# A change to a kernel

A Trainium2 kernel in raw Bass. Each change is traced through the code before it is run; then its result is given, and at the end why.

## The inputs

From the reference program:

~~~python
D_MODEL = 1024
BATCH = 1
SEQ = 512
DEPTH = 1
D_MIX = D_MODEL
N_GROUPS = 4
GROUP_W = D_MIX // N_GROUPS
A_HEADS = 4
A_QK_DIM = GROUP_W // A_HEADS // 2
A_V_DIM = 2 * A_QK_DIM
B_HEADS = 4
B_HEAD_DIM = GROUP_W // B_HEADS
MOBA_BLOCK = 256
MOBA_TOPK = 3
C_HEADS = 4
C_V_DIM = GROUP_W // C_HEADS
C_K_DIM = C_V_DIM // 2
GLA_RANK = 16
GLA_TAU = 16.0
GLA_CHUNK = 64
D_WIDTH = GROUP_W
D_BLOCKS = 4
D_BLOCK_DIM = D_WIDTH // D_BLOCKS
CONV_W = 4
LRU_C = 8.0
N_EXPERTS = 32
TOP_K = 4
D_FF = D_MODEL
SWIGLU_ALPHA = 1.702
SWIGLU_LIMIT = 7.0
MOE_BLOCK = 128
Q_BLOCK = 128
EPS = 1e-6
A_Q = A_HEADS * 2 * A_QK_DIM
A_K = A_HEADS * 2 * A_QK_DIM
A_V = A_HEADS * A_V_DIM
B_Q = GROUP_W
B_K = GROUP_W
B_V = GROUP_W
C_Q = C_HEADS * C_K_DIM
C_K = C_HEADS * C_K_DIM
C_V = C_HEADS * C_V_DIM
C_G = GLA_RANK
C_R = C_HEADS * C_V_DIM
D_X = D_WIDTH
D_G = D_WIDTH
D_IN = A_Q + A_K + A_V + B_Q + B_K + B_V + C_Q + C_K + C_V + C_G + C_R + D_X + D_G
DEPTH_2 = 2
NSA_HEADS = 8
N_SELECT = 16
def setup_inputs(seed=0):
    out = dict(first_inputs(seed))
    for name, value in second_inputs(seed + 1).items():
        if name != "x":
            out[name + "_2"] = value
    return out
def setup_inputs(seed=0):
    import zlib
    import numpy as np
    out = dict(_drawn_inputs(seed))
    spreads = {}
    factors = {'a_q_gain': 6.613,
     'a_k_gain': 6.739,
     'a_lam_q1': 2.844,
     'a_lam_k1': 4.531,
     'a_lam_q2': 200.0,
     'b_q_gain': 8.0,
     'b_k_gain': 8.0,
     'c_b_g': 6.244,
     'c_out_gain': 6.771,
     'd_b_a': 8.0,
     'd_b_x': 8.0,
     'router_b': 4.732,
     'exp_b_up': 8.0,
     'exp_b_down': 8.0,
     'cmp_pos_k_2': 7.894,
     'mla_q_norm_2': 8.0,
     'mla_kv_norm_2': 3.315,
     'nsa_out_norm_2': 4.198,
     'mla_out_norm_2': 4.234,
     'mlp_norm_2': 2.885}
    for name, (base, spread) in spreads.items():
        noise = np.random.default_rng([zlib.crc32(name.encode()), seed]).standard_normal(out[name].shape)
        drawn = base * np.exp(spread * noise) if base else spread * noise
        out[name] = __import__('jax').numpy.asarray(drawn.astype(out[name].dtype))
    for name, factor in factors.items():
        out[name] = (out[name] * factor).astype(out[name].dtype)
    return out
~~~

## The kernel

This version passes the check below. Parts that the changes do not touch are left out, as marked.

~~~python
import math
from contextlib import ExitStack, contextmanager
import numpy as np
import concourse.bass as bass
from concourse import mybir
F32 = mybir.dt.float32
BF16 = mybir.dt.bfloat16
F32R = mybir.dt.float32r
I32 = mybir.dt.int32
U32 = mybir.dt.uint32
ALU = mybir.AluOpType
ACT = mybir.ActivationFunctionType
X = mybir.AxisListType.X
P = 128
S = 512
# ... lines 16 to 20 left out
COL = 512
# ... lines 22 to 24 left out
A_HEADS, A_DK, A_DV = 4, 32, 64
B_HEADS, B_DK = 4, 64
# ... lines 27 to 52 left out
    def __init__(self, mm, m, n, evac, eng, chunk=None, finish=None, needs=None):
        self.mm, self.m, self.n, self.evac, self.eng, self.chunk = mm, m, n, evac, eng, chunk
# ... lines 55 to 62 left out
        self.engine, self.sem, self.n = engine, sem, 0
# ... lines 64 to 67 left out
def host_constants():
# ... lines 69 to 72 left out
    out["ident"] = np.eye(P, dtype=f32)
# ... lines 74 to 163 left out
def split_gemm_stage(k, name, jobs, banks=8, last_key=None, norm=None, room=None, beside=None, ready=None, wave=1, turns=0, tails=None, halved=None, loads=None):
# ... lines 165 to 174 left out
    with ExitStack() as ctx:
# ... lines 176 to 179 left out
        bank = [ctx.enter_context(nc.psum_tensor(f"{name}_bank{i}", [P, COL], F32)) for i in range(banks)]
# ... lines 181 to 305 left out
        def _(act):
            def split(c):
# ... lines 308 to 311 left out
                for _, at in pieces(c):
                    nc.scalar.activation(halves.hi[:, at], w[:, at], ACT.Copy).then_inc(hi_made, 1)
# ... lines 314 to 322 left out
def copy_to(k, dst, scale=None, bias=None):
    nc = k.nc
    def evac(e, chain, psum):
        src = psum if dst.shape == psum.shape else psum
        if e == "act":
            if scale is None and bias is None:
                return nc.scalar.activation(dst, src, ACT.Copy)
# ... lines 330 to 341 left out
def split_transpose_stage(k, name, blocks, ready):
    nc = k.nc
    with ExitStack() as ctx:
        turned, hi_made, lo_made = (nc.alloc_semaphore(f"{name}_{s}") for s in ("turned", "hi_made", "lo_made"))
        bank = [ctx.enter_context(nc.psum_tensor(f"{name}_bank{i}", [P, COL], F32)) for i in range(8)]
# ... lines 347 to 349 left out
        def _(pe):
            for n, (src, _, _) in enumerate(blocks):
                for t in range(NT):
                    tr = nc.tensor.transpose(bank[n][:, t * P:(t + 1) * P], src[t], k.ident[:])
                tr.then_inc(turned, 1)
        @block.scalar
        def _(act):
            for n, (src, dst, factor) in enumerate(sources):
                if n >= len(ready):
                    act.wait_ge(turned, n - len(ready) + 1)
                nc.scalar.activation(dst.hi, src, ACT.Copy, scale=factor).then_inc(hi_made, 1)
# ... lines 361 to 365 left out
class NormTurn:
    def __init__(self, k, name, parts, dst, ctx, bank, room):
        self.k, self.parts, self.dst, self.bank = k, parts, dst, bank
# ... lines 369 to 373 left out
        self.squared, self.rooted, self.inverted, self.spread = (
            nc.alloc_semaphore(f"{name}_{s}") for s in ("squared", "rooted", "inverted", "spread"))
        self.turned, self.whole, self.hi_made, self.lo_made = (
            nc.alloc_semaphore(f"{name}_{s}") for s in ("turned", "whole", "hi_made", "lo_made"))
# ... lines 378 to 400 left out
    def vector_diagonals(self, dve):
        k, nc = self.k, self.k.nc
        for n in range(len(self.rows)):
            dve.wait_ge(self.rooted, n + 1)
            nc.vector.reciprocal(self.inv[:, n:n + 1], self.rms[:, n:n + 1]).then_inc(self.inverted, 1)
            dve.wait_ge(self.inverted, n + 1)
            nc.vector.tensor_scalar(self.diagonal[n], k.ident[:], self.inv[:, n:n + 1], None, ALU.mult).then_inc(self.spread, 1)
# ... lines 408 to 416 left out
    def scalar_halves(self, act):
        nc = self.k.nc
        for j in range(ND):
# ... lines 420 to 426 left out
            else:
                nc.scalar.activation(self.dst.hi[:, j, :], self.bank[j][:], ACT.Copy, scale=scale).then_inc(self.hi_made, 1)
# ... lines 429 to 441 left out
class TileNorm:
    def __init__(self, k, name, ctx, xn, dst, bank, evac_done=None, rank=None, first=None, halves_ahead=False, junk=None, x_loaded=None, gain_loaded=None):
        self.k, self.xn, self.dst, self.bank, self.evac_done, self.rank, self.first = k, xn, dst, bank, evac_done, rank, first
        self.halves_ahead, self.junk, self.x_loaded, self.gain_loaded = halves_ahead, junk, x_loaded, gain_loaded
        self.squared, self.rooted, self.inverted, self.scaled, self.turned, self.hi_made, self.lo_made = (
            k.nc.alloc_semaphore(f"{name}_{s}") for s in ("squared", "rooted", "inverted", "scaled", "turned", "hi_made", "lo_made"))
# ... lines 448 to 462 left out
    def scale(self, dve, t):
        k, nc = self.k, self.k.nc
        dve.wait_ge(self.rooted, t + 1)
        nc.vector.reciprocal(self.inv[:, t:t + 1], self.rms[:, t:t + 1]).then_inc(self.inverted, 1)
        dve.wait_ge(self.inverted, t + 1)
# ... lines 468 to 473 left out
    def turn(self, pe, t):
# ... lines 475 to 478 left out
        for j in range(ND):
            tr = nc.tensor.transpose(self.bank[2 * j // ND][:, j % (ND // 2) * P:(j % (ND // 2) + 1) * P],
                                     self.xn[t % len(self.xn)][:, j * P:(j + 1) * P], self.k.ident[:])
# ... lines 482 to 486 left out
    def hi(self, act, t):
        for h in range(2):
            hi, _, turned = self.half(t, h)
            act.wait_ge(self.turned, 2 * t + h + 1)
            self.k.nc.scalar.activation(hi, turned, ACT.Copy).then_inc(self.hi_made, 1)
# ... lines 492 to 542 left out
        self.hi(act, 1)
        self.square(act, 2)
        self.square(act, 3)
        self.hi(act, 2)
        self.hi(act, 3)
    def vector_halves(self, dve):
        self.lo(dve, 0)
        self.lo(dve, 1)
        self.scale(dve, 2)
        self.scale(dve, 3)
        self.lo(dve, 2)
        self.lo(dve, 3)
    def wait_block(self, pe, j):
        if j == 0:
            self.wait_tiles(pe, 1)
def norm_rows_stage(k, name, src, dst, gain, shift, store, hT=None, spill=None):
    nc = k.nc
    with ExitStack() as ctx:
        squared, rooted, inverted, gained, made = (nc.alloc_semaphore(f"{name}_{s}") for s in ("squared", "rooted", "inverted", "gained", "made"))
        turned, stored, spilled = (nc.alloc_semaphore(f"{name}_{s}") for s in ("turned", "stored", "spilled"))
        squares = ctx.enter_context(nc.sbuf_tensor(f"{name}_squares", [P, 2, D], BF16))
        ss, rms, inv = (ctx.enter_context(nc.sbuf_tensor(f"{name}_{s}", [P, NT], F32)) for s in ("ss", "rms", "inv"))
        bank = [ctx.enter_context(nc.psum_tensor(f"{name}_bank{i}", [P, COL], F32)) for i in range(ND)]
        block = ctx.enter_context(nc.Block())
        @block.sync
        def _(sp):
            if spill is not None:
                sp.dma_start(spill[0:S, :].rearrange("(t p) d -> p t d", p=P), src[:]).then_inc(spilled, 16)
            for t in range(NT):
                sp.wait_ge(made, t + 1)
                sp.dma_start(store[t * P:(t + 1) * P, :], dst[:, t, :]).then_inc(stored, 16)
            sp.wait_ge(stored, 16 * NT)
            if spill is not None:
                sp.wait_ge(spilled, 16)
        @block.scalar
        def _(act):
            for t in range(NT):
                if t >= 2:
                    act.wait_ge(squared, t - 1)
                nc.scalar.activation(squares[:, t % 2, :], src[:, t, :], ACT.Square, accum_out=ss[:, t:t + 1]).then_inc(squared, 1)
            act.wait_ge(squared, NT)
            nc.scalar.activation(rms[:], ss[:], ACT.Sqrt, bias=k.eps[:], scale=1.0 / D).then_inc(rooted, 1)
            for j in range(0, ND if hT is not None else 0, 2):
                act.wait_ge(turned, j + 1)
                nc.scalar.activation(hT[:, j, :], bank[j][:], ACT.Copy)
        @block.vector
        def _(dve):
            def shifted(t):
                dve.wait_ge(gained, t + 1)
                nc.vector.tensor_tensor(dst[:, t, :], dst[:, t, :], shift, ALU.add).then_inc(made, 1)
            dve.wait_ge(rooted, 1)
            nc.vector.reciprocal(inv[:], rms[:]).then_inc(inverted, 1)
            dve.wait_ge(inverted, 1)
            for t in range(NT):
                nc.vector.scalar_tensor_tensor(dst[:, t, :], src[:, t, :], inv[:, t:t + 1], gain, ALU.mult,
                                               ALU.mult).then_inc(made if shift is None else gained, 1)
                if shift is not None and t >= 1:
                    shifted(t - 1)
            if shift is not None:
                shifted(NT - 1)
            for j in range(1, ND if hT is not None else 0, 2):
                dve.wait_ge(turned, j + 1)
                nc.vector.tensor_copy(hT[:, j, :], bank[j][:])
        @block.tensor
        def _(pe):
            for t in range(NT if hT is not None else 0):
                pe.wait_ge(made, t + 1)
                for j in range(ND):
                    tr = nc.tensor.transpose(bank[j][:, t * P:(t + 1) * P], dst[:, t, j * P:(j + 1) * P], k.ident[:])
                    if t == NT - 1:
                        tr.then_inc(turned, 1)
def columns_of(src, c0, w):
    return [src[:, t, c0:c0 + w] for t in range(NT)]
def attention_stage(k, name, steps, last_key=None, beside=None):
    nc = k.nc
    maps, n_steps = 2, len(steps)
    with ExitStack() as ctx:
        def sem(s):
            return nc.alloc_semaphore(f"{name}_{s}")
        def sb(s, shape):
# ... lines 623 to 629 stand in the diff
        total = sb("total", [P, 4, maps])
        inv = sb("inv", [P, 4, maps])
        sc = [ctx.enter_context(nc.psum_tensor(f"{name}_s{b}", [P, maps, COL], F32)) for b in range(2)]
        tr = [ctx.enter_context(nc.psum_tensor(f"{name}_t{m}", [P, COL], F32)) for m in range(maps)]
        ov = [ctx.enter_context(nc.psum_tensor(f"{name}_o{b}", [P, COL], F32)) for b in range(2)]
        aside = beside and beside(ctx, out_taken)
        block = ctx.enter_context(nc.Block())
        def keys(n):
            return P * (steps[n].i + 1)
        @block.sync
        def _(sp):
            if last_key is not None:
                load_chunks(k, sp, last_key)
            if aside:
                aside.sync(sp)
        @block.tensor
        def _(pe):
            def scores(n):
                st, b, nk = steps[n], n % 2, keys(n)
                if n >= 2:
                    pe.wait_ge(exp_ready, maps * (n - 1))
                for m in range(maps):
                    nc.tensor.matmul(sc[b][:, m, 0:nk], st.q[m], st.k[m][:, 0:nk], start=True, stop=False)
                for m in range(maps):
                    mm = nc.tensor.matmul(sc[b][:, m, nk - P:nk], k.ident_half[:], k.causal_half[:], start=False, stop=True)
                mm.then_inc(scores_ready, 1)
            def turn(n):
                st, b = steps[n], n % 2
                for m in range(maps):
                    pe.wait_ge(exp_ready, maps * n + m + 1)
                    if n >= 1:
                        pe.wait_ge((taken_act, taken_dve)[m], n)
                    for j in range(st.i + 1):
                        t = nc.tensor.transpose(tr[m][:, j * P:(j + 1) * P], p[:, b, m, j * P:(j + 1) * P], k.ident[:])
                    t.then_inc(turned, 1)
# ... lines 665 to 686 stand in the diff
                b, nk = n % 2, keys(n)
                act.wait_ge(bias_ready, n + 1)
                if n >= 2:
                    act.wait_ge(turned, maps * (n - 1))
                if n >= 4:
                    act.wait_ge(inverted, n - 3)
                for m in range(maps):
                    nc.scalar.activation(p[:, b, m, 0:nk], sc[b][:, m, 0:nk], ACT.Exp, bias=neg[:, b, m:m + 1],
                                         accum_out=total[:, n % 4, m:m + 1]).then_inc(exp_ready, 1)
            def take(n):
                b, nk = n % 2, keys(n)
                if n >= 2:
# ... lines 699 to 704 stand in the diff
            for n in range(n_steps):
                if n + 1 < n_steps:
# ... lines 707 to 712 stand in the diff
        def _(dve):
            chain = Chain(dve, step_dve)
            def maxima(n):
                b, nk = n % 2, keys(n)
                dve.wait_ge(scores_ready, n + 1)
                if n >= 2:
                    dve.wait_ge(exp_ready, maps * (n - 1))
                nc.vector.tensor_reduce(neg[:, b, :], sc[b][:, :, 0:nk], X, ALU.max, negate=True).then_inc(bias_ready, 1)
            def take(n):
                b, nk = n % 2, keys(n)
                if n >= 2:
                    dve.wait_ge(values_ready, n - 1)
                dve.wait_ge(turned, maps * n + 2)
                nc.vector.tensor_copy(pt[:, b, 1, 0:nk], tr[1][:, 0:nk]).then_inc(taken_dve, 1)
            def inverses(n):
                st, c = steps[n], n % 4
                dve.wait_ge(exp_ready, maps * (n + 1))
                if n >= 4:
                    dve.wait_ge(out_taken, n - 3)
                nc.vector.reciprocal(inv[:, c, :], total[:, c, :]).then_inc(inverted, 1)
                dve.wait_ge(inverted, n + 1)
# ... lines 734 to 740 stand in the diff
            take(0)
            for n in range(n_steps):
                if n + 2 < n_steps:
                    maxima(n + 2)
# ... lines 745 to 753 stand in the diff
        self.k, self.mod_rows, self.mod_dram, self.out_taken, self.made = k, mod_rows, mod_dram, out_taken, made
        self.v = tok[:, :, OUT_A:OUT_A + 256].rearrange("p t (h w) -> p t h w", w=A_DV)
        self.squared, self.summed, self.rooted, self.inverted = (nc.alloc_semaphore(f"head_norm_{s}") for s in ("squared", "summed", "rooted", "inverted"))
        self.rows_stored, self.rows_spread = nc.alloc_semaphore("mod_rows_stored"), nc.alloc_semaphore("mod_rows_spread")
        self.sq = ctx.enter_context(nc.sbuf_tensor("head_norm_sq", [P, NT, A_HEADS, A_DV], F32))
        self.ss, self.rms, self.inv = (ctx.enter_context(nc.sbuf_tensor(f"head_norm_{s}", [P, NT, A_HEADS], F32)) for s in ("ss", "rms", "inv"))
    def sync(self, sp):
        sp.dma_start(self.mod_dram.rearrange("(i q n) -> q i n", q=PARTS, n=COL // PARTS), self.mod_rows[0:P:BR]).then_inc(self.rows_stored, 16)
        sp.wait_ge(self.rows_stored, 16)
        for i in (0, 3):
            sp.dma_start(self.k.mod[:, i, :], row(self.mod_dram[i * D:(i + 1) * D])).then_inc(self.rows_spread, 16)
        for i in range(2):
            sp.dma_start(self.k.mod_cols[:, i, :], column(self.mod_dram[(i + 1) * D:(i + 2) * D]), allow_slow_non_contiguous=True).then_inc(self.rows_spread, 16)
        sp.wait_ge(self.rows_spread, 64)
    def scalar(self, act, n):
        nc = self.k.nc
        if n == self.made:
            act.wait_ge(self.out_taken, self.made)
            nc.scalar.activation(self.sq[:], self.v, ACT.Square).then_inc(self.squared, 1)
        if n == self.made + 1:
            act.wait_ge(self.summed, 1)
            nc.scalar.activation(self.rms[:], self.ss[:], ACT.Sqrt, bias=self.k.eps[:], scale=1.0 / A_DV).then_inc(self.rooted, 1)
    def vector(self, dve, n):
        k, nc = self.k, self.k.nc
        if n == self.made - 2:
            dve.wait_ge(self.rows_spread, 64)
            nc.vector.scalar_tensor_tensor(k.mod_cols[:, 1, :], k.mod_cols[:, 1, :], 1.0, k.norm2[:], ALU.add, ALU.mult)
        if n == self.made + 1:
            dve.wait_ge(self.squared, 1)
            nc.vector.tensor_reduce(self.ss[:], self.sq[:], X, ALU.add).then_inc(self.summed, 1)
        if n == self.made + 2:
            dve.wait_ge(self.rooted, 1)
            nc.vector.reciprocal(self.inv[:], self.rms[:]).then_inc(self.inverted, 1)
            dve.wait_ge(self.inverted, 1)
            nc.vector.tensor_tensor(self.v, self.v, self.inv[:].unsqueeze(3).to_broadcast([P, NT, A_HEADS, A_DV]), ALU.mult)
def both_heads(k, dst):
    dst = dst.rearrange("p (m d) -> p m d", m=2)
    def out(chain, psum, inv):
        return k.nc.vector.tensor_tensor(dst, psum, inv.unsqueeze(2).to_broadcast(list(dst.shape)), ALU.mult)
    return out
def turned_x(tok):
    return [tok[:, j // 2, D + j % 2 * S:D + j % 2 * S + S] for j in range(ND)]
def opening_stage(k, a, tok, glow, dxg):
    nc = k.nc
    chunks, width = FIRST_MOD, COL // PARTS
    first_group = k.n_groups
    for n in range(chunks):
        k.last_group[k.chunk_no[("ada", n)]] = first_group + n + 1
    k.n_groups += chunks
    with ExitStack() as ctx:
        def sb(s, shape):
            return ctx.enter_context(nc.sbuf_tensor(f"open_{s}", shape, F32))
        def sem(s):
            return nc.alloc_semaphore(f"open_{s}")
        cond = k.cond
        c_col = sb("c_col", [P, ND])
        ss, rms, inv = (sb(s, [P, NT]) for s in ("ss", "rms", "inv"))
        cond_rows = glow[:, 0:ND * BR].rearrange("p (k n) -> p k n", n=BR)
        ada_b = tok[0:1, 0:2, 0:D]
        squares = tok[:, 2, 0:D // 2].bitcast(BF16)
        mod_rows = tok[:, 3, 0:chunks * width].rearrange("p (n c) -> p n c", c=width)
        xn = dxg[:].rearrange("p (b a) s -> p b (a s)", b=2)
        y = tok[:, :, D:].rearrange("p a (b s) -> p a b s", b=2)
        made, c_loaded, b_loaded, ident_loaded, x_loaded = sem("made"), sem("c_loaded"), sem("b_loaded"), sem("ident_loaded"), [sem(f"x_loaded{t}") for t in range(NT)]
        norm_loaded = sem("norm_loaded")
        activated, spread = sem("activated"), sem("spread")
        squared, rooted, inverted, scaled, turned, taken = (sem(s) for s in ("squared", "rooted", "inverted", "scaled", "turned", "taken"))
        rows_taken, rows_turned, shifted = sem("rows_taken"), sem("rows_turned"), sem("shifted")
        hi_made, lo_made = sem("hi_made"), sem("lo_made")
        turn = [ctx.enter_context(nc.psum_tensor(f"open_turn{b}", [P, D], F32)) for b in range(2)]
        bank = [ctx.enter_context(nc.psum_tensor(f"open_mod{b}", [P, COL], F32)) for b in range(2)]
        column_bank = ctx.enter_context(nc.psum_tensor("open_columns", [P, COL], F32))
        (w0,), halves = chunk_view(k, ("in1", 0)), split_chunk(k, ("in1", 0))
        piece = [slice(ND * i // PIECES, ND * (i + 1) // PIECES) for i in range(PIECES)]
        block = ctx.enter_context(nc.Block())
        @block.sync
        def _(sp):
            sp.dma_start(c_col[:], column(a["c"][0]), allow_slow_non_contiguous=True).then_inc(c_loaded, 16)
            for t in range(NT):
                sp.dma_start(k.x[:, t, :], a["x"][0, t * P:(t + 1) * P, :]).then_inc(x_loaded[t], 16)
            load_chunks(k, sp, ("ada", SLOTS - 1))
        @block.tensor
        def _(pe):
            def turn_rows(t):
# ... lines 838 to 842 left out
                for j in range(ND):
                    tr = nc.tensor.transpose(turn[t % 2][:, j * P:(j + 1) * P], xn[:, t % 2, j * P:(j + 1) * P], k.ident[:])
# ... lines 845 to 863 left out
            def turn_mod(n):
                pe.wait_ge(rows_taken, n + 1)
                nc.tensor.transpose(column_bank[:, n * P:(n + 1) * P], mod_rows[:, n, :], k.ident[:]).then_inc(rows_turned, 1)
# ... lines 867 to 874 left out
        def _(act):
            act.dma_start(k.ident[:], a["const_ident"]).then_inc(ident_loaded, 16)
# ... lines 877 to 889 left out
            for t in range(NT):
                act.wait_ge(turned, t + 1)
                nc.scalar.activation(y[:, :, :, t * P:(t + 1) * P], turn[t % 2][:].rearrange("p (a b s) -> p a b s", b=2, s=P),
                                     ACT.Copy).then_inc(taken, 1)
            def take_rows(n):
                act.wait_ge(k.groups_done, first_group + n + 1)
                nc.scalar.activation(mod_rows[:, n, :], bank[n % 2][:, 0:width], ACT.Copy).then_inc(rows_taken, 1)
# ... lines 897 to 899 left out
            for at in piece:
                nc.scalar.activation(halves.hi[:, at], w0[:, at], ACT.Copy).then_inc(hi_made, 1)
            take_rows(chunks - 1)
        @block.vector
        def _(dve):
# ... lines 905 to 908 left out
            for t in range(NT):
                dve.wait_ge(rooted, t + 1)
                nc.vector.reciprocal(inv[:, t:t + 1], rms[:, t:t + 1]).then_inc(inverted, 1)
                dve.wait_ge(inverted, t + 1)
# ... lines 913 to 923 left out
class Modulated:
# ... lines 925 to 934 left out
    def scalar_halves(self, act):
        nc = self.k.nc
        for j in range(ND):
# ... lines 938 to 940 left out
            nc.scalar.activation(self.dst.hi[:, j, :], self.y[j], ACT.Copy).then_inc(self.hi_made, 1)
# ... lines 942 to 954 left out
class SmallLoads:
# ... lines 956 to 971 left out
    def vector(self, dve, n):
        k = self.k
        if n == 34:
            dve.wait_ge(self.loaded, 16 * self.count)
            k.nc.vector.tensor_copy(k.ident_half[:], k.ident[:])
# ... lines 977 to 986 left out
        mm = [(w[:, j, lo:lo + P], k.hT[:, j, :]) for j in range(ND)]
# ... lines 988 to 1002 left out
def mixing_stage(k, a, tok, fm, glow, dxg, qk, mod_rows):
# ... lines 1004 to 1012 left out
    heads = [(c0, w) for c0, w in ((0, A_DK), (256, A_DK), (768, B_DK), (1024, B_DK))]
    count = [NT * 256 // w for _, w in heads]
    at = [sum(count[:i]) for i in range(len(heads) + 1)]
    with ExitStack() as ctx:
        def sem(s):
            return nc.alloc_semaphore(f"mixing_{s}")
        def sb(s, shape, dt=F32):
            return ctx.enter_context(nc.sbuf_tensor(f"mixing_{s}", shape, dt))
# ... lines 1021 to 1034 left out
        bank = [ctx.enter_context(nc.psum_tensor(f"mixing_bank{i}", [P, COL], F32)) for i in range(8)]
# ... lines 1036 to 1054 left out
        turned, turn_taken, step_act, step_dve = sem("turned"), [sem("turn_taken_act"), sem("turn_taken_dve")], sem("step_act"), sem("step_dve")
# ... lines 1056 to 1058 left out
        def head_view(i):
            c0, w = heads[i]
            return tok[:, :, c0:c0 + 256].rearrange("p t (n w) -> p t n w", w=w)
        def square_view(i):
            return ksub[:, 2 + i % 2].rearrange("p n s -> p (n s)").rearrange("p (t n w) -> p t n w", t=NT, w=heads[i][1])
# ... lines 1064 to 1069 left out
        def _(pool):
# ... lines 1071 to 1091 left out
            pool.wait_ge(summed, len(heads))
            spread_tile(3)
        @block.tensor
        def _(pe):
# ... lines 1096 to 1128 left out
            def turn_keys(t):
# ... lines 1130 to 1133 left out
                nc.tensor.transpose(kt_bank[:, 0:P], kout[:, tile(t)], k.ident[:]).then_inc(kt_ready, 1)
# ... lines 1135 to 1162 left out
            def turn(n):
                c0 = heads[n // 2][0] + n % 2 * P
# ... lines 1165 to 1173 left out
                for t in range(NT):
                    tr = nc.tensor.transpose(turn_bank[n % 4][:, tile(t)], tok[:, t, c0:c0 + P], k.ident[:])
# ... lines 1176 to 1207 left out
        def _(act):
            chain = Chain(act, step_act)
            def take_mod(i):
                act.wait_ge(k.groups_done, first_group + i + 1)
                nc.scalar.activation(mod_rows[:, i, :], mod_bank[i % 2][:, 0:width], ACT.Copy).then_inc(mod_taken, 1)
# ... lines 1213 to 1224 left out
            def take_turned(n):
# ... lines 1226 to 1228 left out
                nc.scalar.activation(qk[:, n, :], turn_bank[n % 4][:], ACT.Copy, scale=k.gain_cols[:, n // 2:n // 2 + 1]).then_inc(turn_taken[0], 1)
# ... lines 1230 to 1274 left out
            act.wait_ge(summed, len(heads))
# ... lines 1276 to 1293 left out
        def _(dve):
            chain = Chain(dve, step_dve)
            def convolve(j):
                chain(nc.vector.tensor_scalar(xc[:, j, :], dxg[:, j, :], k.conv_w[:, CONV_W - 1, j:j + 1],
                                              k.conv_b[:, j:j + 1], ALU.mult, ALU.add))
                for back in range(1, CONV_W):
                    tap = nc.vector.scalar_tensor_tensor(xc[:, j, back:], dxg[:, j, :S - back], k.conv_w[:, CONV_W - 1 - back, j:j + 1],
                                                         xc[:, j, back:], ALU.mult, ALU.add)
                    if back < CONV_W - 1:
# ... lines 1303 to 1307 left out
            def normalize(i):
                shape = [P, NT, count[i] // NT, heads[i][1]]
# ... lines 1310 to 1399 left out
            dve.wait_ge(summed, len(heads))
# ... lines 1401 to 1560 left out
class Routing:
    first = 0
    def __init__(self, k, ctx, at, job_bank, bank, evac_done, rank, final, h2_dram, x_dram):
        self.k, self.bank, self.evac_done, self.rank, self.final, self.h2_dram, self.x_dram = k, bank, evac_done, rank, final, h2_dram, x_dram
        nc = k.nc
        def sem(s):
            return nc.alloc_semaphore(f"route_{s}")
        def sb(s, shape, dt=F32):
            return ctx.enter_context(nc.sbuf_tensor(f"route_{s}", shape, dt))
# ... lines 1570 to 1602 left out
        self.squared, self.rooted, self.inverted, self.scaled, self.turned, self.taken_act, self.taken_dve = (
            sem(s) for s in ("squared", "rooted", "inverted", "scaled", "turned", "taken_act", "taken_dve"))
# ... lines 1605 to 1609 left out
        self.step = sem("step")
# ... lines 1611 to 1620 left out
    def normalize(self, act, t):
        act.wait_ge(self.inverted, t + 1)
        self.k.nc.scalar.activation(self.xn[:, t, :], self.k.x[:, t, :], ACT.Copy, scale=self.inv[:, t:t + 1]).then_inc(self.scaled, 1)
        act.wait_ge(self.scaled, t + 1)
        act.dma_start(self.h2_dram[t * P:(t + 1) * P, :], self.xn[:, t, :]).then_inc(self.stored, 16)
    def take_first(self, act, t):
        act.wait_ge(self.turned, 2 * t + 1)
        self.k.nc.scalar.activation(self.hT[:, t % 2, 0:ND // 2, :], self.turn_bank[0][:].rearrange("p (j s) -> p j s", s=P), ACT.Copy).then_inc(self.taken_act, 1)
    def take_part(self, act, t):
# ... lines 1630 to 1632 left out
        self.k.nc.scalar.activation(self.part[:, t % 2, :], self.part_bank, ACT.Copy).then_inc(self.part_taken, 1)
    def scalar_before(self, act, n):
        pass
    def scalar_after(self, act, n):
# ... lines 1637 to 1651 left out
        if n == self.final[3]:
# ... lines 1653 to 1657 left out
            for t in range(NT):
                act.wait_ge(self.rows_hit, 1)
                nc.scalar.activation(self.row_place[:, self.of(t)], self.row_hot[:, self.of(t)], ACT.Copy, scale=k.place_no[:, t:t + 1]).then_inc(self.rows_made, 1)
# ... lines 1661 to 1670 left out
    def invert(self, dve, t):
        dve.wait_ge(self.rooted, t + 1)
        self.k.nc.vector.reciprocal(self.inv[:, t:t + 1], self.rms[:, t:t + 1]).then_inc(self.inverted, 1)
    def take_second(self, dve, t):
        dve.wait_ge(self.turned, 2 * t + 2)
        self.k.nc.vector.tensor_copy(self.hT[:, t % 2, ND // 2:, :], self.turn_bank[1][:].rearrange("p (j s) -> p j s", s=P)).then_inc(self.taken_dve, 1)
    def choose(self, dve, t):
        k, nc, chain = self.k, self.k.nc, self.chain
        dve.wait_ge(self.inverted, t + 1)
# ... lines 1680 to 1688 left out
    def vector_after(self, dve, n):
        if n == 0:
            self.chain = Chain(dve, self.step)
# ... lines 1692 to 1763 left out
    def turn(self, pe, t):
# ... lines 1765 to 1767 left out
        if t >= 1:
            pe.wait_ge(self.taken_act, t)
            pe.wait_ge(self.taken_dve, t)
        for j in range(ND):
            tr = self.k.nc.tensor.transpose(self.turn_bank[2 * j // ND][:, j % (ND // 2) * P:(j % (ND // 2) + 1) * P], self.k.x[:, t, j * P:(j + 1) * P], self.k.ident[:])
            if j % (ND // 2) == ND // 2 - 1:
                tr.then_inc(self.turned, 1)
    def part_logits(self, pe, t):
        nc = self.k.nc
        pe.wait_ge(self.taken_act, t + 1)
        pe.wait_ge(self.taken_dve, t + 1)
# ... lines 1779 to 1800 left out
        mm = self.k.nc.tensor.matmul(self.count_bank, self.k.ones[:], self.mask[:, t, :], start=(t == 0), stop=(t == NT - 1))
# ... lines 1802 to 1816 left out
    def tensor_before(self, pe, n):
        k, nc = self.k, self.k.nc
        if n == 0:
            for j in range(ND):
                nc.tensor.matmul(self.bias_bank, k.mod_cols[:, 0, j:j + 1].to_broadcast([P, P]), k.router_w[:, j, :], start=(j == 0), stop=False)
            nc.tensor.matmul(self.bias_bank, k.router_b[:].to_broadcast([NE, P]), k.ident[0:NE, 0:NE], start=False, stop=True).then_inc(self.biased, 1)
# ... lines 1823 to 1857 left out
def expert_stage(k, a, h2_dram, x_dram):
# ... lines 1859 to 1861 left out
    with ExitStack() as ctx:
        def sem(s):
            return nc.alloc_semaphore(f"moe_{s}")
        def sb(s, shape, dt=F32):
            return ctx.enter_context(nc.sbuf_tensor(f"moe_{s}", shape, dt))
        def ps(s):
            return ctx.enter_context(nc.psum_tensor(f"moe_{s}", [P, COL], F32))
# ... lines 1869 to 1886 left out
        gate_ready, sig_ready, hid_ready, step = sem("gate"), sem("sig"), sem("hid"), sem("step")
# ... lines 1888 to 1978 left out
        def _(pe):
            def turn_rows():
                for j in range(2):
                    tr = nc.tensor.transpose(turn_r[:, j * P:(j + 1) * P], rows[:, j * P:(j + 1) * P], k.ident[:])
# ... lines 1983 to 1989 left out
            def turn_hidden(b):
                pe.wait_ge(hid_ready, b)
                pe.wait_ge(hid_taken, b)
                for h in range(2):
                    tr = nc.tensor.transpose(turn_h[:, h * P:(h + 1) * P], hid_by_unit[:, h, :], k.ident[:])
# ... lines 1995 to 2051 left out
        def _(act):
            def take_hidden(b):
                act.wait_ge(hid_turned, b)
                nc.scalar.activation(hidT, turn_h[:, 0:2 * P].rearrange("p (h n) -> p h n", n=P), ACT.Copy).then_inc(hid_taken, 1)
# ... lines 2056 to 2067 left out
        def _(dve):
# ... lines 2069 to 2076 left out
            def hidden(b):
# ... lines 2078 to 2081 left out
                nc.vector.tensor_scalar(lin, lin, LIMIT, -LIMIT, ALU.min, ALU.max).then_inc(step, 1)
# ... lines 2083 to 2085 left out
                nc.vector.tensor_tensor(gate, gate, sig, ALU.mult).then_inc(step, 1)
                dve.wait_ge(step, b * 2 + 2)
                nc.vector.scalar_tensor_tensor(hid, lin, 1.0, gate, ALU.add, ALU.mult).then_inc(hid_ready, 1)
            def output(b):
                dve.wait_ge(y_ready, b)
                dve.sem_inc(bias_seen, 1)
                dve.wait_ge(down_done, b * DOWNS + DOWNS)
                nc.vector.tensor_tensor(whole, down[:, 0:YCOLS], bias_down, ALU.add).then_inc(down_taken, 1)
                dve.wait_ge(down_taken, b + 1)
                dve.wait_ge(y_free, b)
                nc.vector.scalar_tensor_tensor(y, whole, k.row_gate[:, bass.ds(b, 1)], out_scale, ALU.mult, ALU.mult).then_inc(y_ready, 1)
            def rest(e):
                with dve.Fori(first_block(dve, e) + 1, first_block(dve, e + 1)) as b:
                    hidden(b)
                    output(b)
# ... lines 2101 to 2117 left out
            with dve.Fori(1, NE) as e:
# ... lines 2119 to 2121 left out
                output(begin)
                spread_bias(bias_down, bias_row[:, UPW:], e, 1)
                rest(e)
            output(first_block(dve, NE))
# ... lines 2126 to 2133 left out
class Rotation:
    def __init__(self, k, l, tok, o, gates, pos, ctx, evac_done, first=0, before=None):
        self.k, self.l, self.tok, self.o, self.gates, self.pos, self.evac_done = k, l, tok, o, gates, pos, evac_done
        self.first, self.before = first, before or {"act": 0, "dve": 0}
        nc = k.nc
        self.turned, self.added, self.latest = (nc.alloc_semaphore(f"rot{l}_{s}") for s in ("turned", "added", "latest"))
        self.kw_turned, self.kw_added = nc.alloc_semaphore(f"rot{l}_kw_turned"), nc.alloc_semaphore(f"rot{l}_kw_added")
        self.summed, self.rooted, self.inverted, self.normed = (nc.alloc_semaphore(f"rot{l}_{s}") for s in ("summed", "rooted", "inverted", "normed"))
# ... lines 2142 to 2193 left out
    def vector(self, dve, n):
        nc, k, n = self.k.nc, self.k, n - self.first
        if n == 9:
            dve.wait_ge(self.rooted, 2)
            nc.vector.reciprocal(self.inv[:], self.rms[:]).then_inc(self.inverted, 1)
            dve.wait_ge(self.inverted, 1)
# ... lines 2200 to 2240 left out
def prepare_stage(k, l, tok, o, gates, pos, qT, ksT, mqT, mkT, mv):
# ... lines 2242 to 2248 left out
    with ExitStack() as ctx:
        def sb(s, shape):
            return ctx.enter_context(nc.sbuf_tensor(f"prep{l}_{s}", shape, F32))
        def sem(s):
            return nc.alloc_semaphore(f"prep{l}_{s}")
# ... lines 2254 to 2274 left out
        biased, shifted, raised, weighed, ca_turned, ca_taken, valued, step = (
            sem(t) for t in ("biased", "shifted", "raised", "weighed", "ca_turned", "ca_taken", "valued", "step"))
        ov = ctx.enter_context(nc.psum_tensor(f"prep{l}_o", [P, NT, COL], F32))
        low = [ctx.enter_context(nc.psum_tensor(f"prep{l}_bank{i}", [P, COL], F32)) for i in range(4)]
        bank = [b[:] for b in low] + [ov[:, t, :] for t in range(NT)]
# ... lines 2280 to 2298 left out
        def _(pe):
            def turn(out, src):
                for t in range(NT):
                    tr = nc.tensor.transpose(out[:src[t].shape[-1], t * P:(t + 1) * P], src[t], k.ident[:])
# ... lines 2303 to 2349 left out
            for m in range(2):
                tr = nc.tensor.transpose(bank[1][:, m * P:(m + 1) * P], hid[:, m * P:(m + 1) * P], k.ident[:])
# ... lines 2352 to 2384 left out
            for g, out in enumerate((bank[3], bank[1])):
                pe.wait_ge(weighed, g + 1)
                for t in range(NT):
                    tr = nc.tensor.transpose(out[:, t * P:(t + 1) * P], s[g][:, t].rearrange("p r n -> p (r n)"), k.ident[:])
                tr.then_inc(ca_turned, 1)
            pe.wait_ge(mq_taken, H2)
            for g in range(G2):
                pe.wait_ge(ca_taken, g + 1)
                for t in range(NT):
                    mm = nc.tensor.matmul(ov[:, t, g * 256:(g + 1) * 256], pT[:, g, t * P:(t + 1) * P], vbd[:, g, :], start=True, stop=True)
# ... lines 2395 to 2401 left out
        def _(act):
            def take_up(n):
                act.wait_ge(upped, n + 1)
                nc.scalar.activation(*up_out(n), ACT.Copy).then_inc(up_act, 1)
            for i, gain in ((0, k.q_norm[:, l, 0:1]), (2, k.kv_norm[:, l, :])):
                act.wait_ge(lat_turned, i + 1)
                nc.scalar.activation(lat[:, i, :], bank[i], ACT.Copy, scale=gain).then_inc(lat_act, 1)
            for r in (0, 2):
                act.wait_ge(q_turned, r + 1)
                nc.scalar.activation(qT[:, r, :], bank[4 + r], ACT.Copy, scale=SCALE).then_inc(q_act, 1)
            for j, b in ((1, 3), (0, 2)):
                act.wait_ge(ks_turned, 2 - j)
                nc.scalar.activation(ksT[:, j, :], bank[b], ACT.Copy).then_inc(ks_taken, 1)
# ... lines 2415 to 2417 left out
            for h in range(H2):
                nc.scalar.activation(mkT[DN:DQ, h, :], bank[3][DN:DQ, :], ACT.Copy).then_inc(kr_spread, 1)
# ... lines 2420 to 2424 left out
            for g in range(G2):
                nc.scalar.activation(kcmp[64 * g:64 * g + 64, :], bank[2][64 * g:64 * g + 64, g * CPAD:(g + 1) * CPAD], ACT.Copy).then_inc(kcmp_made, 1)
            for n in (16, 18):
                take_up(n)
            def take_q(h):
                act.wait_ge(mq_turned, h + 1)
                nc.scalar.activation(mqT[:, h, :], bank[4 + h % 4][:DQ, :], ACT.Copy, scale=MSCALE).then_inc(mq_taken, 1)
# ... lines 2432 to 2442 left out
            for g, b in enumerate((bank[3], bank[1])):
                act.wait_ge(ca_turned, g + 1)
                nc.scalar.activation(pT[:, g, :], b, ACT.Copy).then_inc(ca_taken, 1)
        @block.vector
        def _(dve):
            chain = Chain(dve, step)
# ... lines 2449 to 2524 left out
            for g in range(G2):
                c = slice(g * 256, (g + 1) * 256)
                nc.vector.tensor_tensor(o[:, :, c].rearrange("p t (r d) -> p t r d", d=DK2), ov[:, :, c].rearrange("p t (r d) -> p t r d", d=DK2),
                                        inv[:, g].unsqueeze(3).to_broadcast([P, NT, R2, DK2]), ALU.mult)
def latent_stages(k, l, tok, o, gates, pos):
    nc = k.nc
    OUT = H2 * DQ
    with ExitStack() as ctx:
        def sb(s, shape):
            return ctx.enter_context(nc.sbuf_tensor(f"lat{l}_{s}", shape, F32))
# ... lines 2535 to 2568 left out
        mm = [(w[:, j, cols], k.hT[:, j, :]) for j in range(ND)]
# ... lines 2570 to 2620 left out
def part2(k, a, x_dram, out):
    nc = k.nc
    with ExitStack() as ctx:
        def sb(s, shape):
            return ctx.enter_context(nc.sbuf_tensor(s, shape, F32))
# ... lines 2626 to 2643 left out
class Program:
# ... lines 2645 to 2657 left out
    def sb(self, name, shape, dt=F32):
        return self.ctx.enter_context(self.nc.sbuf_tensor(name, shape, dt))
# ... lines 2660 to 2683 left out
def build(nc, a, out):
# ... lines 2685 to 2687 left out
    with ExitStack() as ctx:
# ... lines 2689 to 2693 left out
        k.ident, k.causal_bias = k.sb("ident", [P, P]), k.constant("causal_bias")
# ... lines 2695 to 2770 left out
~~~

## The check

Each version is built for the chip and then run in the instruction-level simulator with its race detector on. The run must end, and the outputs must be finite and agree with the reference within bounds. A version can fail by a data race, a semaphore race, a deadlock, NaN or inf, wrong values, a read of memory that it has not written, or a refusal by the build. The simulator fills memory that was never written with NaN and refuses most reads of bytes that still belong to an earlier tile. The race detector takes semaphore waits and drains, with what follows from them, as order. Queue order serves between TensorE's matmuls and transposes, except in the row-tile case below; on another engine it does not order a compute instruction's write after an earlier compute instruction's read, whatever the distance. It also counts as data races, when nothing orders them, two engines on one PSUM bank and 32-partition quadrant, reads included; two matmuls from different row tiles of one tiling mode into one bank and quadrant; and two Pool instructions in which different Q7 cores both read or both write the same 16 partitions, the cores being counted from each operand's start partition. A wait on an engine's compute instruction covers its earlier compute instructions. Most reads of SBUF or PSUM bytes last written under another tensor's name are refused, padding included.

## Change 1, to the kernel above

~~~diff
--- before.py
+++ after.py
@@ -623,7 +623,8 @@
             return ctx.enter_context(nc.sbuf_tensor(f"{name}_{s}", shape, F32))
         scores_ready, bias_ready, exp_ready, turned = sem("scores"), sem("bias"), sem("exp"), sem("turned")
         taken_act, taken_dve, values_ready, out_taken = sem("taken_act"), sem("taken_dve"), sem("values"), sem("out")
-        step_dve, inverted = sem("step"), sem("inverted")
+        step_dve, inverted, lifted, backed = sem("step"), sem("inverted"), sem("lifted"), sem("backed")
+        heads = sb("heads", [P, 2, P])
         p = sb("p", [P, 2, maps, S])
         pt = sb("pt", [P, 2, maps, S])
         neg = sb("neg", [P, 2, maps])
@@ -665,22 +666,32 @@
             def values(n):
                 st, b = steps[n], n % 2
                 if n >= 2:
+                    pe.wait_ge(lifted, n - 1)
+                pe.wait_ge(taken_act, n + 1)
+                pe.wait_ge(taken_dve, n + 1)
+                for j in range(st.i + 1):
+                    for m in range(maps):
+                        mm = nc.tensor.matmul(ov[b][m * 64:(m + 1) * 64, 2 * P:3 * P], st.v(m, j),
+                                              pt[:, b, m, j * P:(j + 1) * P], start=(j == 0), stop=(j == st.i))
+                mm.then_inc(values_ready, 1)
+            def back(n):
+                b = n % 2
+                pe.wait_ge(lifted, n + 1)
+                if n >= 2:
                     pe.wait_ge(out_taken, n - 1)
-                for m in range(maps):
-                    pe.wait_ge((taken_act, taken_dve)[m], n + 1)
-                    for j in range(st.i + 1):
-                        mm = nc.tensor.matmul(ov[b][:, m * 64:(m + 1) * 64], pt[:, b, m, j * P:(j + 1) * P],
-                                              st.v(m, j), start=(j == 0), stop=(j == st.i))
-                mm.then_inc(values_ready, 1)
+                nc.tensor.transpose(ov[b][:, 0:P], heads[:, b, :], k.ident[:]).then_inc(backed, 1)
             scores(0)
             scores(1)
             turn(0)
             for n in range(n_steps):
                 if n + 2 < n_steps:
                     scores(n + 2)
+                if n >= 1:
+                    back(n - 1)
                 if n + 1 < n_steps:
                     turn(n + 1)
                 values(n)
+            back(n_steps - 1)
         @block.scalar
         def _(act):
             def exps(n):
@@ -699,6 +710,12 @@
                     act.wait_ge(values_ready, n - 1)
                 act.wait_ge(turned, maps * n + 1)
                 nc.scalar.activation(pt[:, b, 0, 0:nk], tr[0][:, 0:nk], ACT.Copy).then_inc(taken_act, 1)
+            def lift(n):
+                b = n % 2
+                act.wait_ge(values_ready, n + 1)
+                if n >= 2:
+                    act.wait_ge(backed, n - 1)
+                nc.scalar.activation(heads[:, b, :], ov[b][:, 2 * P:3 * P], ACT.Copy).then_inc(lifted, 1)
             exps(0)
             take(0)
             exps(1)
@@ -707,6 +724,7 @@
                     take(n + 1)
                 if n + 2 < n_steps:
                     exps(n + 2)
+                lift(n)
                 if aside:
                     aside.scalar(act, n)
         @block.vector
@@ -734,7 +752,7 @@
                 if st.gate is not None:
                     chain(nc.vector.tensor_tensor(inv[:, c, :], inv[:, c, :], st.gate, ALU.mult))
             def output(n):
-                dve.wait_ge(values_ready, n + 1)
+                dve.wait_ge(backed, n + 1)
                 steps[n].out(chain, ov[n % 2][:, 0:maps * 64].rearrange("p (m d) -> p m d", m=maps), inv[:, n % 4, :]).then_inc(out_taken, 1)
             maxima(0)
             maxima(1)
@@ -745,9 +763,11 @@
                 if n + 1 < n_steps:
                     take(n + 1)
                 inverses(n)
-                output(n)
+                if n >= 1:
+                    output(n - 1)
                 if aside:
                     aside.vector(dve, n)
+            output(n_steps - 1)
 class MixRest:
     def __init__(self, k, tok, mod_rows, mod_dram, ctx, out_taken, made):
         nc = k.nc
~~~

### Trace

1. Hunks in order.
   - Hunk 1 adds semaphores `lifted` and `backed`, plus SBUF `heads` [P, 2, P] F32 (1 KiB per partition).
   - Hunk 2 changes `values(n)`. The stationary operand is now `st.v(m, j)` and the moving operand is the `pt` slice. Output goes to `ov[b][m*64:(m+1)*64, 256:384]`. Its `out_taken` wait becomes `lifted`. The new `back(n)` transposes `heads[:, b, :]` into `ov[b][:, 0:128]`. The PE loop runs `back(n-1)` between `scores(n+2)` and `turn(n+1)`, with one `back` after the loop.
   - Hunk 3 adds ACT `lift(n)`, copying `ov[b][:, 256:384]` to `heads[:, b, :]`.
   - Hunk 4 calls `lift(n)` after `exps(n+2)`.
   - Hunk 5 makes `output(n)` wait on `backed`.
   - Hunk 6 delays DVE `output` by one iteration.

2. Shapes. A matmul computes lhsT.T @ rhs. With lhsT = v [128 keys, 64] and rhs = pt [128 keys, 128 queries], the result is [64, 128], and it lands on partitions 0-63 or 64-127. `heads[:, b, :]` is then [(m d), queries]. Its transpose is [queries, (m d)], which is the layout `output` reads through `"p (m d) -> p m d"`. All operands are F32. The output width of 128 columns stays inside one bank. The arithmetic is right.

3. Do the interleaved groups over m destroy each other's `has_written` bits? Both have `start=(j == 0)` in the same bank. The Trainium skill's PSUM page says the clear covers the bank times only the quadrants written. m=0 writes quadrants 0 and 1, and m=1 writes quadrants 2 and 3, so neither touches the other. Both matmuls use all 128 rows and differ only in column tile, so the row-tile rule does not apply. The transpose in `back(n)` starts after `lifted >= n+1`, when the group in that bank has finished. That closes accumulation.

4. Is `heads` ordered? `lift(n)` writes slot n%2 after `act.wait_ge(backed, n - 1)`, so `back(n-2)` has read it. `back(n)` reads after `lifted >= n+1`. All 128 partitions and 128 columns are written first, under the same name. Both directions hold.

5. `back(n)` against the earlier reader of columns 0:128: it waits `out_taken >= n-1`, so `output(n-2)` is done. That write is safe.

6. `values(n)` against readers of its bank: previously `pe.wait_ge(out_taken, n - 1)` stood here and covered `output(n-2)`. It is replaced by `lifted >= n-1`, which covers only `lift(n-2)`. Can another wait imply `output(n-2)`? Take n=2, bank 0, with `output(0)` as the reader.
   - DVE order: maxima(0), maxima(1), take(0); iteration 0: maxima(2), take(1), inverses(0); iteration 1: maxima(3), take(2), inverses(1), output(0).
   - PE iteration 2, up to `values(2)`: `scores(4)` waits `exp_ready >= 6`. `back(1)` waits `lifted >= 2`, and with n=1 has no `out_taken` wait. `turn(3)` waits `exp_ready` 7 and 8, `taken_act >= 3` and `taken_dve >= 3`. `values(2)` waits `lifted >= 1` and taken counts of 3.
   - `taken_dve = 3` is take(2), which comes before output(0) on DVE. exps(3) needs `bias_ready >= 4`, which is maxima(3), also before output(0). `lifted = 2` is lift(1), which follows values(1) and exps(3). None of these follows output(0).
   - `output(0)` itself waits `backed >= 1`, met by `back(0)` in PE iteration 1, ahead of values(1). This gives no order against values(2).

7. A middle trip, n=6: `back(5)` waits `out_taken >= 4`, covering outputs 0..3. `values(6)` writes bank 0, which `output(4)` reads. `taken_dve >= 7` is take(6), in DVE iteration 5 before output(4). exps(7) waits `inverted >= 4`, which is inverses(3), earlier still. The gap persists. The `aside` could add an order only at single steps: `MixRest.scalar` waits `out_taken` only at n == made. The other asides' lines are left out in part, but a call without any `aside` is allowed, and `MixRest` leaves the other trips uncovered.

8. Do disjoint columns excuse it? `values(2)` writes columns 256:384 on all four quadrants, while `output(0)` reads columns 0:128 on all 128 partitions of the same 2 KiB bank. The PSUM page says a TensorE write and a VectorE read in one bank × quadrant collide even at disjoint columns, and the check counts this as a data race. The accesses are unordered, so the detector has cause.

9. The same kind of pair on ACT: `lift(2)` reads bank 0 after `values_ready >= 3` and `backed >= 1`. `output(0)` reads bank 0 after `backed >= 1`. Nothing places output(0) before lift(2), so there are two engines reading one bank and quadrant. This is a second conflict of the same kind.

10. Could a deadlock come first? For trip n, `lift(n)` needs values(n), which needs turn(n+1) and taken n+1. exps(n+1) was issued in ACT iteration n-1 and take(n) likewise. `back(n-1)` needs lift(n-1), which needs only values(n-1). `output(n-1)` on DVE needs back(n-1), issued before turn(n+1). At n == made, ACT waits for `out_taken >= made`, which is output(made-1) in DVE iteration made. It needs turn(made+1) and back(made-1), both reachable without later ACT work. The tail: `back(n_steps-1)` waits for lift(n_steps-1), then the last output runs. No cycle appears.

11. Semaphore counts: `lifted`, `backed` and `values_ready` each have one incrementing engine and in-order counts. PSUM allocation is unchanged and SBUF grows by 1 KiB; the total cannot be formed. The ACT read of PSUM and the PE transpose into PSUM are both legal operands.

12. Weighing: the numbers look right and the waits do not cycle. The removed `out_taken` wait in `values` leaves PE writes, and then the ACT lift, unordered with the DVE read of the same bank, from n=2 on. This depends on missing order rather than on a rare timing. The forecast is a data race by PSUM bank conflict, met at values(2) or lift(2) against output(0).

Verdict before the run: it fails with a data race (chance of passing: 5 in 100).

### Result

The version failed with a data race.

~~~text
PsumBankConflict: PSUM bank conflict (core 0): PE WRITE(mix_o0) and the earlier DVE READ(mix_o0) both use PSUM bank 6, partitions 0-31, and nothing orders them: the earlier instruction is DVE instruction #188 and engine PE is only synchronized with DVE instructions through #185.
Prior Instruction I-3703 : DVE TensorScalarPtr wait:S[mix_step]>=2 out=[dt.float32@tok1_set+6144:[[8192, 128], [1, 64]]] in=[dt.float32@mix_o0_set+64:[[512, 128], [1, 64]], dt.float32@mix_inv_set+1:[[8, 128], [1, 1]], dt.float32@tok1_set+6144:[[8192, 128], [1, 64]]] op0=AluOpType.mult reverse0=False op1=AluOpType.add reverse1=False apply_transpose=False is_tensor_scalar_addr=False is_scalar_tensor_tensor=True is_tensor_tensor_scan=False negate_second_output=False  update:S[mix_out]++1
Current Instruction I-2911 :  PE Matmult wait:S[mix_taken_dve]>=3 out=[dt.float32@mix_o0_set+256:[[512, 64], [1, 128]]] in=[dt.float32@mix_pt_set:[[2048, 128], [1, 128]], dt.float32@tok1_set+512:[[8192, 128], [1, 64]]] start_tensor_calc=True stop_tensor_calc=False tile_size=(128, 64) tile_position=(0, 0) 
~~~

## Trying a fix

Step 6 found this: Matmult I-2911 is `values(2)` writing `mix_o0` at column 256, the DVE read at column 64 is `output(0)`, and `taken_dve` >= 3 reaches only `take(2)`. Restoring the `out_taken` wait there also orders step 9's `lift(2)`, through `values_ready`.

~~~diff
--- before.py
+++ after.py
@@ -668,4 +668,5 @@
                 if n >= 2:
                     pe.wait_ge(lifted, n - 1)
+                    pe.wait_ge(out_taken, n - 1)
                 pe.wait_ge(taken_act, n + 1)
                 pe.wait_ge(taken_dve, n + 1)
~~~

With `out_taken` >= n - 1, `values(n)` follows `output(n-2)`, and `lift(n)` follows through `values_ready`. A cycle is the new risk, but `output(n-2)` sits in DVE iteration n - 1 and needs `back(n-2)`, `turn(n)` and `scores(n+1)`, all issued on PE before `values(n)`. No space or count changes. What remains is a second fault in a left-out aside or in another caller's `st.v` shape, which the first report could hide. Chance of passing: 87 in 100.

The patched version passed the check.

The pass confirms that ordering `values(n)` after `output(n-2)` closes the conflict without deadlock in the simulator; the patched version was not run on a chip. The patch cures the fault. The `lifted` wait in `values` and the `out_taken` wait in `back` now add no order, since the restored wait implies both. The overlap of `values(n)` with `output(n-2)` that the wait removes was the fault itself; the new layout and the delayed output stay.

## Why change 1 failed

The deciding rule is in the check and in the Trainium skill's PSUM page: order is needed by bank and 32-partition quadrant, and disjoint columns do not help. Before the change, `pe.wait_ge(out_taken, n - 1)` in `values` protected these lines. The change put `lifted` in its place, which orders only the ACT copy. By that page, an actual overlap on a chip raises `PSUM_COLLISION` and mostly gives the reader wrong data. No chip run is shown.

The trace in hindsight. The forecast was right. Step 6 decided it: no PE wait before `values(2)` follows `output(0)`; step 8 supplied the bank rule. Step 9 is false: "Nothing places output(0) before lift(2)". `exps(4)` precedes `lift(2)` on ACT and waits `bias_ready` >= 5, from `maxima(4)`, which DVE issues after `output(0)`. Step 12 repeats it. In a call without any `aside`, the ACT pair is open only for the last two lifts, where no `exps(n + 2)` is issued (not run); in the patched version `values_ready` follows `out_taken`, closing it. Step 10's "needs only values(n-1)" is also false: `lift(n-1)` waits `backed` >= n-2 for n >= 3, though no cycle follows. The result settles the PE pair; the passing run shows the new layout and waits work in the simulator.

To carry over. When a PSUM bank gains a second region and its reader is delayed, check that every access by another engine to that bank, in the quadrants the reader touches, is still ordered with that reader, directly or through other waits. A wait for the new region's reader replaces the old wait only if it, alone or with the other waits, implies that order.
